# A change to a kernel

A Trainium2 kernel in Tile. Each change is traced through the code before it is run; then its result is given, and at the end why.

## The inputs

From the reference program:

~~~python
D_MODEL = 1024
BATCH = 1
SEQ = 1024
DEPTH = 1
MIX_W = D_MODEL // 2
NSA_HEAD_DIM = 64
NSA_HEADS = MIX_W // NSA_HEAD_DIM
NSA_KV_GROUPS = 2
NSA_HPG = NSA_HEADS // NSA_KV_GROUPS
NSA_KV_W = NSA_KV_GROUPS * NSA_HEAD_DIM
NSA_CMP_BLOCK = 32
NSA_CMP_STRIDE = 16
NSA_CMP_HIDDEN = 256
NSA_SEL_BLOCK = 64
NSA_N_SEL = 16
NSA_WINDOW = 512
Q_BLOCK = 128
NSA_IN = MIX_W + 6 * NSA_KV_W + 3 * NSA_HEADS
RWKV_HEAD_DIM = 64
RWKV_HEADS = MIX_W // RWKV_HEAD_DIM
RWKV_DECAY_RANK = 64
RWKV_AAA_RANK = 64
RWKV_GATE_RANK = 128
RWKV_VRES_RANK = 32
RWKV_LN_EPS = 64e-5
RWKV_IN = 3 * MIX_W + RWKV_DECAY_RANK + RWKV_AAA_RANK + RWKV_GATE_RANK
GDN_HEAD_DIM = 128
GDN_HEADS = MIX_W // GDN_HEAD_DIM
GDN_CONV = 4
GDN_CHUNK = 64
GDN_IN = 4 * MIX_W + 2 * GDN_HEADS
GATE_IN = 3 * D_MODEL
D_IN = NSA_IN + RWKV_IN + GDN_IN + GATE_IN
D_FF = 4 * D_MODEL
EPS = 1e-6
NEG = -1e30
FORCE = 1e4
kernel_name = 'hybrid_nsa_rwkv7_gdn_block'
_first_inputs = setup_inputs
~~~

The reference program's inputs, by name, type and shape:

~~~text
x: float32 [1, 1024, 1024]
norm_mix_g: float32 [1, 1024]
w_in: float32 [1, 1024, 8224]
nsa_q_norm: float32 [1, 64]
nsa_k_norm: float32 [1, 3, 64]
nsa_cmp_pos: float32 [1, 2, 32, 64]
nsa_cmp_w1: float32 [1, 2, 2048, 256]
nsa_cmp_w2: float32 [1, 2, 256, 64]
rwkv_mu: float32 [1, 1792]
rwkv_w0: float32 [1, 512]
rwkv_w_up: float32 [1, 64, 512]
rwkv_a0: float32 [1, 512]
rwkv_a_up: float32 [1, 64, 512]
rwkv_g_up: float32 [1, 128, 512]
rwkv_k_k: float32 [1, 512]
rwkv_k_a: float32 [1, 512]
rwkv_r_k: float32 [1, 512]
rwkv_ln_w: float32 [1, 512]
rwkv_ln_b: float32 [1, 512]
rwkv_v0: float32 [0, 512]
rwkv_vres_down: float32 [0, 1024, 32]
rwkv_vres_up: float32 [0, 32, 512]
gdn_conv_w: float32 [1, 4, 1536]
gdn_a_log: float32 [1, 4]
gdn_dt_bias: float32 [1, 4]
gdn_norm_w: float32 [1, 128]
w_branch: float32 [1, 3, 512, 1024]
w_out: float32 [1, 1024, 1024]
norm_ffn_g: float32 [1, 1024]
w_ff1: float32 [1, 1024, 4096]
w_ff2: float32 [1, 4096, 1024]
~~~

## The kernel

This version passes the check below. Parts that the changes do not touch are left out, as marked.

~~~python
import math
from collections import deque
from contextlib import ExitStack
import concourse.bass as bass
import concourse.tile as tile
from concourse import mybir
from concourse.masks import make_identity
from concourse._compat import with_exitstack
F32 = mybir.dt.float32
F32R = mybir.dt.float32r
BF16 = mybir.dt.bfloat16
AF = mybir.ActivationFunctionType
OP = mybir.AluOpType
# ... lines 14 to 16 left out
P = 128
S = 1024
D = 1024
# ... lines 20 to 71 left out
        self.tc, self.nc, self.time = tc, tc.nc, 0.0
        self.last = self.anchor = None
        self.dense = False
    def matmul(self, out, lhsT, rhs, **kw):
        m, n = lhsT.free_size(), out.free_size()
        if lhsT.dtype == F32:
            self.time += (2 * n + 64 if m <= 64 else 4 * max(n, P)) / 2400
        else:
            self.time += max(n, 64) / 2400
        return self.note(self.nc.tensor.matmul(out, lhsT=lhsT, rhs=rhs, **kw))
    def transpose(self, out, x, ident):
        self.time += (0.04 if x.free_size() <= 64 else 0.109)
        return self.note(self.nc.tensor.transpose(out, x, ident))
# ... lines 85 to 91 left out
class Block:
    def __init__(self, ctx, tc, a, out):
        self.ctx, self.tc, self.nc, self.a, self.out = ctx, tc, tc.nc, a, out
        self.te = Tensor(tc)
        self.jobs, self.waiting, self.tasks = [], deque(), []
# ... lines 97 to 106 left out
    def tl(self, tag, bufs, shape=None, dt=F32, name=None):
        return self.wk.tile(shape or [P, 512], dt, name=name or tag, tag=tag, bufs=bufs)
    def mps(self, tag="m", bufs=2):
        return self.psm.tile([P, 512], F32, name="mps", tag=tag, bufs=bufs)
    def task(self, gen, order, when=None):
        t = Task(gen, order, when)
        self.tasks.append(t)
        return t
# ... lines 115 to 118 left out
    def dense_step(self):
        if self.current is None:
# ... lines 121 to 123 left out
            elif len(self.waiting) > self.keep:
                j = Task(self.fill(*self.waiting.popleft()), 0)
# ... lines 126 to 128 left out
        at = self.tc.cur_priority
        self.tc.cur_priority = at + self.delta
        self.te.dense, self.te.anchor = True, self.te.last
        self.current.step(lambda: self.te.time)
        self.te.dense = False
# ... lines 134 to 137 left out
    def run(self, until):
        now = lambda: self.te.time
        while not until():
            if self.owed > 0.64 and self.dense_step():
                self.owed -= 0.64
                continue
            can = [t for t in self.tasks if t.when is None or t.when()]
            due = [t for t in can if t.ready <= now()]
            if due:
                t = min(due, key=lambda t: t.order)
                at = now()
                self.te.fresh = None
                t.step(now)
                self.te.last = self.te.fresh or self.te.last
                self.owed = min(self.owed + self.share * (now() - at), 2.0)
                if t.done:
                    self.tasks.remove(t)
            elif self.dense_step():
                self.owed = max(self.owed - 0.64, 0.0)
            else:
                assert can, "no task can go on"
                self.te.time = min(t.ready for t in can)
# ... lines 160 to 162 left out
    def constants(self):
        nc, c, a = self.nc, self.const, self.a
        self.ident = c.tile([P, P], F32, name="ident")
# ... lines 166 to 175 left out
        at = 0
# ... lines 177 to 191 left out
        ps = self.mps("d")
# ... lines 193 to 206 left out
        raw = pool.tile([P, kt, cols], F32, name="wraw", tag="wraw", bufs=raws)
        nc.sync.dma_start(out=raw, in_=src.rearrange("(k p) c -> p k c", p=P))
        hi = pool.tile([P, kt, cols], F32R, name="whi", tag="whi", bufs=bufs)
# ... lines 210 to 220 left out
    def mm3_steps(self, ps, w, m, rhs, n, kt, k0=0, kts=None):
# ... lines 222 to 229 left out
    def norm_T(self, xs, gain, hi, lo, pool, psum, bufs):
        nc = self.nc
        xn = []
        for x in xs:
            sq = pool.tile([P, D], F32, name="nsq", tag="nsq", bufs=bufs)
# ... lines 235 to 251 left out
        for half in range(2):
# ... lines 253 to 261 left out
        ps = {half: self.psf.tile([P, 512], F32, name="fps") for half in halves}
# ... lines 263 to 314 left out
    def flip(self, ps, x, n=4):
# ... lines 316 to 367 left out
        for half in range(2):
            nc.scalar.activation(out=wa[half][0:64], in_=wa[half][0:64], func=AF.Tanh)
            nc.scalar.activation(out=gd[half], in_=gd[half], func=AF.Sigmoid)
        self.mark = mark = [0] * 8 + [9, 9, 9]
# ... lines 372 to 398 left out
    def _rwkv_unit(self, u, jobs, rkv, wa, gd, consts, shared):
        nc, col, a = self.nc, self.col, self.a
        pp, q = u // 4, u % 4
        hf, t0 = q // 2, q % 2 * 256
        mark = self.mark
# ... lines 404 to 423 left out
        tt, ts, stt = nc.vector.tensor_tensor, nc.vector.tensor_scalar, nc.vector.scalar_tensor_tensor
# ... lines 425 to 454 left out
        sq = ta("sq")
# ... lines 456 to 462 left out
        for x in range(2):
            ts(out=pr(k2)[:, x], in0=pr(av)[:, x], scalar1=1.0, scalar2=one("rwkv_k_a", x), op0=OP.subtract, op1=OP.mult)
        stt(out=pr(k2), in0=pr(k2), scalar=1.0, in1=k, op0=OP.add, op1=OP.mult)
# ... lines 466 to 469 left out
        for x, t in enumerate((k2, kk)):
            for h in range(2):
                tt(out=BK[HH[h], :, :, 1 - (x ^ h)], in0=ch2(t)[HH[h]], in1=ch2(WI)[HH[h]], op=OP.mult)
        mark[u] = 1
        yield LAT[1]
        yield lambda: mark[u - 1] >= 3
        ps = ps_tile()
        for i in range(4):
            two = slice(i * P, i * P + P)
            self.te.matmul(ps[:, 2 * i:2 * i + 2], lhsT=sq[:, two], rhs=sums[:, 4], start=True, stop=True)
# ... lines 480 to 485 left out
        ts(out=n2[:, 0:8], in0=n2[:, 0:8], scalar1=EPS, scalar2=None, op0=OP.add)
# ... lines 487 to 490 left out
        for i in range(2):
            m = lambda y, n: gmask[n, y, None, None, :].to_broadcast([n.stop - n.start, 2, 2, 64])
            for h in range(2):
# ... lines 494 to 502 left out
                tt(out=G[i][:, :, :, h], in0=pv[:, :, :, 1], in1=m(0, slice(0, P)), op=OP.mult)
                yield LAT[2]
        nc.gpsimd.tensor_tensor(out=LTc, in0=LTc, in1=n2[:, 0:8, None].to_broadcast([P, 8, 64]), op=OP.mult)
# ... lines 506 to 510 left out
        KB, VS = (self.tl(n, KVBUF, [P, 2, 4, 2, 64]) for n in ("KB", "VS"))
        for e in range(2):
            pv = self.flip(ps_tile(), lambda c: BK[:, e, c].rearrange("p x t -> p (x t)"))
            nc.scalar.copy(KB[:, e], pv)
            yield LAT[4]
        pv = self.flip(ps_tile(), lambda i: v[:, i // 2, t0 + i % 2 * P:t0 + i % 2 * P + P])
        for h in range(2):
            for c in range(2):
                copy = nc.scalar.copy if h else nc.vector.tensor_copy
                copy(VS[HH[1 - h], :, c::2, h], pv[HH[c], :, h].rearrange("p (e i) j -> p e i j", e=2))
        yield LAT[4]
        mark[u] = 2
        yield lambda: mark[u - 1] >= 3
# ... lines 524 to 526 left out
        nc.gpsimd.tensor_tensor(out=ch(L16), in0=LTc, in1=m16[:, None, :].to_broadcast([P, 8, 64]), op=OP.mult)
        def mm8(lhs, rhs, tag):
            ps = ps_tile(tag, 1)
            for c in range(8):
                x = slice(c * 64, c * 64 + 64)
                for h in HH:
                    self.te.matmul(ps[h, x], lhsT=lhs[h, x], rhs=rhs[h, x], start=True, stop=True)
            return ps
        mark[u] = 2.5
        yield LAT[12]
        ps = mm8(L16, T16, "i")
        X = L16
        nc.scalar.copy(X, ps)
        yield LAT[6]
        ps = mm8(U16, X, "i")
        tt(out=T16, in0=ps, in1=T16, op=OP.add)
        T32 = T16
        yield LAT[6]
        yield lambda: mark[u - 2] >= 5
        U64 = self.tl("U64", 2)
        pv = self.flip(ps_tile("i", 1), lambda i: T32[:, i * P:(i + 1) * P])
        for h in range(2):
            for c in range(2):
                copy = nc.scalar.copy if h else nc.vector.tensor_copy
                copy(ch(U64)[HH[h], c::2], pv[HH[c], :, h])
        X32 = wk.tile([P, 8, 32], F32, name="X32", tag="X32", bufs=1)
        UC, TC = ch(U64), ch(T32)
        ps = ps_tile("i", 1).rearrange("p (c t) -> p c t", t=32)
# ... lines 555 to 557 left out
        nc.scalar.copy(X32[32:64], ps[32:64, 0:8])
        nc.vector.tensor_copy(X32[96:P], ps[96:P, 0:8])
        yield LAT[6]
        ps = ps_tile("i", 1).rearrange("p (c t) -> p c t", t=32)
# ... lines 562 to 564 left out
        nc.scalar.copy(UC[0:32, :, 32:64], ps[0:32, 0:8])
        nc.vector.tensor_copy(UC[64:96, :, 32:64], ps[64:96, 0:8])
        mark[u] = 3
        yield lambda: mark[u - 1] >= 5
# ... lines 569 to 572 left out
        for c in range(4):
            g, ag = (t[c // 2][:, :, c % 2] for t in (G, AG))
            kb, vs = KB[:, :, c], VS[:, :, c]
            if c == 2:
                yield lambda: mark[u - 1] >= 6
                vb = self.tl("vb", 1)
                for h in range(2):
                    o = HH[1 - h]
                    bonus = n2[o, 8:16].rearrange("p (x c) -> p x c", x=2)[:, :, :, None]
                    nc.gpsimd.tensor_tensor(out=ch2(vb)[HH[h]], in0=VS[o, :, :, h], in1=bonus.to_broadcast([64, 2, 4, 64]), op=OP.mult)
                mark[u] = 4
# ... lines 584 to 592 left out
            for h in range(2):
                o = HH[h]
                nc.gpsimd.tensor_tensor(out=Zw[o], in0=vs[o, :, h], in1=wcx[o, :, c, None].to_broadcast([64, 2, 64]), op=OP.mult)
# ... lines 596 to 605 left out
            for h in range(2):
                o = HH[h]
                tt(out=vs[o, :, h], in0=pv[o, 1], in1=n2x[o, :, c, None].to_broadcast([64, 2, 64]), op=OP.mult)
            yield LAT[9]
            for x, h, o in heads:
                self.te.matmul(pv[o, 2, x], lhsT=kb[:, x, h], rhs=vs[:, x, h], start=True, stop=True)
            if c < 3:
                for x, h, o in heads:
                    stt(out=VS[o, x, c + 1, h], in0=pv[o, 2, x], scalar=wcx[o, x, c:c + 1], in1=Zw[o, x], op0=OP.mult, op1=OP.add)
            else:
                Z = wk.tile([P, 2, 64], F32, name="Z0", tag="Z0", bufs=3)
                for x in range(2):
                    stt(out=Z[:, x], in0=pv[:, 2, x], scalar=wcx[:, x, c:c + 1], in1=Zw[:, x], op0=OP.mult, op1=OP.add)
# ... lines 619 to 623 left out
        nc.scalar.copy(Y, psy)
        mark[u] = 5
# ... lines 626 to 629 left out
        nc.vector.tensor_reduce(out=st[:, 0], in_=Yc, axis=AX, op=OP.add)
        ts(out=st[:, 0], in0=st[:, 0], scalar1=1.0 / 64, scalar2=None, op0=OP.mult)
        bc = lambda ap: ap[:, :, None].to_broadcast([P, 8, 64])
        bl = lambda i: ln[:, i, :, None, :].to_broadcast([P, 2, 4, 64])
        tt(out=Yc, in0=Yc, in1=bc(st[:, 0]), op=OP.subtract)
        y2 = t3("yg")
        nc.scalar.activation(out=y2, in_=Y, func=AF.Square)
        nc.vector.tensor_reduce(out=st[:, 1], in_=ch(y2), axis=AX, op=OP.add)
        nc.scalar.activation(out=st[:, 2], in_=st[:, 1], func=AF.Sqrt, scale=1.0 / 64, bias=self.epsln)
        nc.vector.reciprocal(st[:, 2], st[:, 2])
        tt(out=Yc, in0=Yc, in1=bc(st[:, 2]), op=OP.mult)
        tt(out=ch2(Y), in0=ch2(Y), in1=bl(0), op=OP.mult)
        nc.gpsimd.tensor_tensor(out=ch2(Y), in0=ch2(Y), in1=bl(1), op=OP.add)
        nc.gpsimd.tensor_tensor(out=Y, in0=Y, in1=vb, op=OP.add)
        ps = ps_tile("o", 1)
# ... lines 645 to 647 left out
        nc.scalar.copy(gg, ps)
# ... lines 649 to 654 left out
        nc.sync.dma_start(out=self.o_spill["b"][2 * pp:2 * pp + 2, :, q * 256:q * 256 + 256].rearrange("x p t -> p x t"), in_=pr(gg))
        mark[u] = 6
    def small_cols(self):
# ... lines 658 to 667 left out
        for half in range(2):
            ps = self.mps("d")
            n = slice(half * 512, half * 512 + 512)
# ... lines 671 to 674 left out
            nc.scalar.copy(ab[:, n], ps[:64])
        ps = self.mps("d").rearrange("p (s y c) -> p s y c", y=2, c=32)
        for st in range(NST):
            self.te.transpose(ps[:, st].rearrange("p y c -> p (y c)"), ab[:, st * P:(st + 1) * P], self.ident[:64, :64])
        for t, c in ((gates, slice(0, 24)), (self.gab, slice(24, 32))):
            nc.vector.tensor_copy(t, ps[:, :, 0, c])
            nc.vector.tensor_tensor(out=t, in0=ps[:, :, 1, c], in1=t, op=OP.add)
# ... lines 682 to 703 left out
    def gdn_small(self):
        nc, a, c1 = self.nc, self.a, self.const
        tt, ts, stt = nc.vector.tensor_tensor, nc.vector.tensor_scalar, nc.vector.scalar_tensor_tensor
# ... lines 707 to 710 left out
        tl = lambda name: c1.tile([P, 8, 4], F32, name=name)
        x, e, z, z2, p = (self.tl(n, 1, [P, 8, 4]) for n in ("g_x", "g_e", "g_z", "g_z2", "g_p"))
        bc = lambda ap: ap[:, None, :].to_broadcast([P, 8, 4])
        tt(out=x, in0=self.gab[:, :, 0:4], in1=bc(hc[:, 1]), op=OP.add)
        ts(out=e, in0=x, scalar1=-1.0, scalar2=None, op0=OP.mult)
        tt(out=e, in0=x, in1=e, op=OP.max)
        nc.scalar.activation(out=e, in_=e, func=AF.Exp, scale=-1.0)
        ts(out=z, in0=e, scalar1=2.0, scalar2=None, op0=OP.add)
        nc.vector.reciprocal(z, z)
        tt(out=z, in0=z, in1=e, op=OP.mult)
        tt(out=z2, in0=z, in1=z, op=OP.mult)
        ts(out=p, in0=z2, scalar1=1.0 / 19, scalar2=None, op0=OP.mult)
        for k in range(8, 0, -1):
            stt(out=p, in0=p, scalar=1.0 / (2 * k + 1), in1=z2, op0=OP.add, op1=OP.mult)
        stt(out=p, in0=p, scalar=1.0, in1=z, op0=OP.add, op1=OP.mult)
        ts(out=x, in0=x, scalar1=0.0, scalar2=None, op0=OP.max)
        stt(out=x, in0=p, scalar=2.0, in1=x, op0=OP.mult, op1=OP.add)
# ... lines 728 to 732 left out
    def gdn_decay(self):
        nc, c1, g = self.nc, self.wk, self.g_g
        tt = nc.vector.tensor_tensor
        tl = lambda name: c1.tile([P, 8, 4], F32, name=name)
        ps = self.mps()
# ... lines 738 to 745 left out
        tt(out=self.ekl, in0=self.gam[:, 1], in1=self.gam[:, 0], op=OP.subtract)
        ps = self.mps()
        self.te.transpose(ps[:32, :P], self.gam[:, 0].rearrange("p s h -> p (s h)"), self.ident)
# ... lines 749 to 753 left out
    def gdn(self):
# ... lines 755 to 761 left out
        tt, ts, stt = nc.vector.tensor_tensor, nc.vector.tensor_scalar, nc.vector.scalar_tensor_tensor
        def raw_tile(ct):
            raw = self.tl("graw", 2, [P, S + 3])
            nc.gpsimd.memset(raw[:, 0:3], 0.0)
            def take(ps, half):
                nc.scalar.copy(raw[:, 3 + half * 512:515 + half * 512], ps)
            yield from self.proj_T(GD0 + ct * P, take)
            return raw
        def conv(ct, out):
            raw = yield from raw_tile(ct)
            acc = self.tl("gacc", 2, [P, S])
            ts(out=acc, in0=raw[:, 0:S], scalar1=cw[:, ct:ct + 1], scalar2=None, op0=OP.mult)
            for t in range(1, 4):
                stt(out=acc, in0=raw[:, t:t + S], scalar=cw[:, t * 12 + ct:t * 12 + ct + 1], in1=acc, op0=OP.mult, op1=OP.add)
            nc.scalar.activation(out=out, in_=acc.rearrange("p (s t) -> p s t", t=P), func=AF.Silu)
        self.mark = mark = [0] * 8 + [9, 9, 9]
        kqs = {}
        def key(h):
            kqs[h] = self.tl("KQ", 2, [P, NST, 2, P])
            yield from conv(4 + h, kqs[h][:, :, 0, :])
        def value(h):
            vn = self.tl("gv", 2, [P, S])
            yield from conv(8 + h, vn.rearrange("p (s t) -> p s t", t=P))
            return vn
        def gate(h):
            zr = yield from raw_tile(12 + h)
# ... lines 788 to 791 left out
        for h in range(4):
            free = lambda h=h: h < 2 or mark[2 * h - 3] >= 6
            jobs.append([self.job(key(h), free), self.job((lambda h: (yield from conv(h, kqs[h][:, :, 1, :])))(h), free),
                         self.job(value(h), free), self.job(gate(h), free)])
        shared = {}
        units = [self.task(self._gdn_unit(u, jobs[u // 2], kqs, shared), u,
                           lambda u=u: mark[u - 1] >= 2 and mark[u - 3] >= 5) for u in range(8)]
        self.finish(*units)
    def _gdn_norms(self, h, KQ):
        nc = self.nc
        tt, ts = nc.vector.tensor_tensor, nc.vector.tensor_scalar
        ps = self.mps()
        sq = self.tl("gacc", 2, [P, S], name="gsq")
        nc.scalar.activation(out=sq.rearrange("p (s t) -> p s t", t=P), in_=KQ[:, :, 1, :], func=AF.Square)
        for st in range(NST):
            self.te.matmul(ps[:, st:st + 1], lhsT=sq[:, st * P:(st + 1) * P], rhs=self.ones[:, 0:1], start=True, stop=True)
# ... lines 808 to 811 left out
        ts(out=nq, in0=nq, scalar1=float(P) ** -0.5, scalar2=None, op0=OP.mult)
        ts(out=neg, in0=self.eg[:, 0, :, h], scalar1=-1.0, scalar2=None, op0=OP.mult)
        tt(out=egnq, in0=self.eg[:, 0, :, h], in1=nq, op=OP.mult)
# ... lines 815 to 817 left out
    def _gdn_unit(self, u, jobs, kqs, shared):
        nc, mark = self.nc, self.mark
        h, hf = u // 2, u % 2
        tt, ts, stt = nc.vector.tensor_tensor, nc.vector.tensor_scalar, nc.vector.scalar_tensor_tensor
        mps, wk = self.mps, self.wk
# ... lines 823 to 833 left out
        s4 = slice(hf * 4, hf * 4 + 4)
        bc4 = lambda ap: ap[:, :, None].to_broadcast([P, 4, P])
        Dm = self.tl("gD", 2)
        for i, st in enumerate(S4):
            stt(out=Dm[:, i * P:(i + 1) * P], in0=row[:, i * P:(i + 1) * P], scalar=self.gam[:, 0, st, h:h + 1], in1=self.triN,
                op0=OP.subtract, op1=OP.min)
        nc.scalar.activation(out=Dm, in_=Dm, func=AF.Exp)
        Ds = self.tl("gDs", 2)
        nc.gpsimd.tensor_tensor(out=r4(Ds), in0=r4(Dm), in1=self.triS[:, None, :].to_broadcast([P, 4, P]), op=OP.mult)
# ... lines 843 to 847 left out
        for j in range(2):
            ps = mps()
# ... lines 850 to 854 left out
            tt(out=dg, in0=pv[:, :, 0], in1=self.ident[:, None, :].to_broadcast([P, 2, P]), op=OP.mult)
            j2 = slice(2 * j, 2 * j + 2)
            nc.vector.tensor_reduce(out=n2[:, j2], in_=dg, axis=AX, op=OP.add)
            ts(out=n2[:, j2], in0=n2[:, j2], scalar1=EPS, scalar2=None, op0=OP.add)
            nc.vector.reciprocal(bn2[:, j2], n2[:, j2])
            tt(out=bn2[:, j2], in0=bn2[:, j2], in1=self.beta[:, hf * 4 + 2 * j:hf * 4 + 2 * j + 2, h], op=OP.mult)
            ts(out=nbn2[:, j2], in0=bn2[:, j2], scalar1=-1.0, scalar2=None, op0=OP.mult)
            for e in range(2):
                x = slice((2 * j + e) * P, (2 * j + e + 1) * P)
                stt(out=LT[:, x], in0=pv[:, e, 0], scalar=nbn2[:, 2 * j + e:2 * j + e + 1], in1=Ds[:, x], op0=OP.mult, op1=OP.mult)
            y = slice(2 * j * P, (2 * j + 2) * P)
# ... lines 866 to 873 left out
        for dst, src, sc in ((Vn, lambda st: vn[:, st * P:(st + 1) * P], inv_n),
                             (Kg, lambda st: KQ[:, st, 0, :], self.ekl[:, s4, h])):
            ps = mps()
            for i, st in enumerate(S4):
                self.te.transpose(ps[:, i * P:(i + 1) * P], src(st), self.ident)
            tt(out=r4(dst), in0=r4(ps), in1=bc4(sc), op=OP.mult)
            yield GLAT[4]
        mark[u] = 2
        def mm4(lhs, rhs):
            ps = mps("i", 1)
            for i in range(4):
                x = slice(i * P, (i + 1) * P)
                if rhs is None:
                    self.te.transpose(ps[:, x], lhs[:, x], self.ident)
                else:
                    self.te.matmul(ps[:, x], lhsT=lhs[:, x], rhs=rhs[:, x], start=True, stop=True)
            return ps
        yield lambda: mark[u - 1] >= 3
        X = self.tl("gX", 1)
        nc.gpsimd.tensor_tensor(out=r4(X), in0=r4(LT), in1=self.gm[:, None, :].to_broadcast([P, 4, P]), op=OP.mult)
        yield GLAT[5]
        nc.scalar.copy(X, mm4(X, T))
        yield GLAT[6]
        tt(out=T, in0=mm4(U, X), in1=T, op=OP.add)
        yield GLAT[6]
        nc.scalar.copy(U, mm4(T, None))
        L4, T4, U4 = r4(LT), r4(T), r4(U)
        x4 = lambda n: wk.tile([P, 4, n], F32, name="gXb", tag=f"gX{n}", bufs=1)
        i4 = lambda n: mps("i", 1).rearrange("p (x t) -> p x t", t=n)
        X, ps = x4(32), i4(32)
# ... lines 904 to 907 left out
        nc.scalar.copy(X[32:64], ps[32:64, 0:4])
        nc.vector.tensor_copy(X[96:P], ps[96:P, 0:4])
        yield GLAT[6]
        ps = i4(32)
        for i in range(4):
            for j in (0, 64):
                d = slice(j + 32, j + 64)
# ... lines 915 to 917 left out
        nc.scalar.copy(U4[0:32, :, 32:64], ps[0:32, 0:4])
        nc.vector.tensor_copy(U4[64:96, :, 96:P], ps[64:96, 0:4])
        yield GLAT[6]
        X, ps = x4(64), i4(64)
        for i in range(4):
            self.te.matmul(ps[64:P, i], lhsT=L4[0:64, i, 64:P], rhs=T4[0:64, i, 0:64], start=True, stop=True)
        nc.scalar.copy(X[64:P], ps[64:P, 0:4])
        yield GLAT[6]
        ps = i4(64)
        for i in range(4):
            self.te.matmul(ps[0:64, i], lhsT=X[64:P, i], rhs=U4[64:P, i, 64:P], start=True, stop=True)
        nc.scalar.copy(U4[0:64, :, 64:P], ps[0:64, 0:4])
        mark[u] = 3
        yield lambda: mark[u - 1] >= 5 and mark[u - 2] >= 6
# ... lines 932 to 934 left out
        for i, st in enumerate(S4):
            x = slice(i * P, (i + 1) * P)
            ps = mps("c", 1)
            self.te.matmul(ps[:, 0:P], lhsT=KQ[:, st, 0, :], rhs=Z, start=True, stop=True)
            xh = wk.tile([P, P], F32, name="gxh", tag="gxh", bufs=2)
            stt(out=xh, in0=ps[:, 0:P], scalar=neg[:, st:st + 1], in1=Vn[:, x], op0=OP.mult, op1=OP.add)
# ... lines 941 to 943 left out
            ts(out=yb, in0=ps[:, P:2 * P], scalar1=bn2[:, i:i + 1], scalar2=None, op0=OP.mult)
# ... lines 945 to 947 left out
            stt(out=Zn, in0=Z, scalar=self.eg[:, 1, st, h:h + 1], in1=ps[:, 2 * P:3 * P], op0=OP.mult, op1=OP.add)
            py = mps("y", 1)
# ... lines 950 to 953 left out
            stt(out=O[:, x], in0=py[:, P:2 * P], scalar=nq[:, st:st + 1], in1=a1, op0=OP.mult, op1=OP.add)
            Z = Zn
            yield GLAT[8]
        mark[u] = 5
        shared[h][-1] = Z
        sq = self.tl("go2", 1)
        nc.scalar.activation(out=sq, in_=O, func=AF.Square)
        st_ = wk.tile([P, 2, 4], F32, name="gs2", tag="gs2", bufs=2)
        nc.vector.tensor_reduce(out=st_[:, 0], in_=r4(sq), axis=AX, op=OP.add)
        nc.scalar.activation(out=st_[:, 1], in_=st_[:, 0], func=AF.Sqrt, scale=1.0 / P, bias=self.eps)
        nc.vector.reciprocal(st_[:, 1], st_[:, 1])
        tt(out=r4(O), in0=r4(O), in1=bc4(st_[:, 1]), op=OP.mult)
        yield GLAT[9]
        yield lambda: jobs[3].done and mark[u - 1] >= 6
        zs = jobs[3].result
        ps = mps("o", 1)
        for i in range(4):
            self.te.transpose(ps[:, i * P:(i + 1) * P], O[:, i * P:(i + 1) * P], self.ident)
        oc = self.tl("go2", 1, name="goc")
        T_ = slice(hf * 512, hf * 512 + 512)
        stt(out=oc, in0=ps, scalar=self.col["gdn_norm_w"][:, 0:1], in1=zs[:, T_], op0=OP.mult, op1=OP.mult)
        nc.sync.dma_start(out=self.o_spill["c"][h, :, T_], in_=oc)
        mark[u] = 6
    def nsa_consts(self):
        nc, a, c1 = self.nc, self.a, self.const
        self.identb = self.tl("identb", 1, [P, P], BF16)
        nc.gpsimd.tensor_copy(self.identb, self.ident)
# ... lines 981 to 999 left out
        self.qg = self.tl("qg", 1, [P, 1])
        nc.gpsimd.tensor_scalar(out=self.qg, in0=self.col["nsa_q_norm"], scalar1=SC, scalar2=None, op0=OP.mult)
        self.kg = self.tl("kg", 1, [P, 3, 64])
        nc.gpsimd.dma_start(out=self.kg, in_=a["nsa_k_norm"][0].partition_broadcast(P))
    def head_rms(self, x, n, g, gain, outs, sq, tag):
        nc = self.nc
        tt = nc.vector.tensor_tensor
        st = self.wk.tile([P, g], F32, name="hst", tag="hst" + tag, bufs=1)
        nc.scalar.activation(out=sq, in_=x, func=AF.Square)
        nc.vector.tensor_reduce(out=st[:n], in_=sq, axis=AX, op=OP.add)
        nc.scalar.activation(out=st[:n], in_=st[:n], func=AF.Sqrt, scale=1.0 / 64, bias=self.eps[:n])
        nc.vector.reciprocal(st[:n], st[:n])
        tt(out=sq, in0=x, in1=st[:n, :, None].to_broadcast([n, g, 64]), op=OP.mult)
        for o in outs:
            tt(out=o, in0=sq, in1=gain[:n, None, :].to_broadcast([n, g, 64]), op=OP.mult)
    def nsa(self):
        tc = self.tc
        self.run(lambda: len(self.waiting) < 3 * KT and self.current is None)
# ... lines 1018 to 1024 stand in the diff
        with tc.tile_pool(name="nsap", bufs=1, reuse_waits="tile") as wk:
            self.wk = wk
            prep = [self.task(self._nsa_kv(br, half, K2, V2), br * 2 + half)
                    for br, (K2, V2) in enumerate(((K2s, V2s), (K2w, V2w))) for half in range(2)]
            prep.append(self.task(self._nsa_compress(K2c, V2c), 4))
            self.finish(*prep)
        with tc.tile_pool(name="nsaw", bufs=1, reuse_waits="tile") as wk:
            self.wk = wk
            self._nsa_attn(K2s, K2w, V2s, V2w, K2c, V2c)
        self.wk = outer
    def norm64(self, x, gain, tag, out=None):
        nc = self.nc
        sq = self.tl(tag + "sq", 1)
        nc.scalar.activation(out=sq, in_=x, func=AF.Square)
        ps = self.mps("pt", 2)
        for i in range(4):
            self.te.matmul(ps[:, 2 * i:2 * i + 2], lhsT=sq[:, i * P:(i + 1) * P], rhs=self.blk64, start=True, stop=True)
# ... lines 1042 to 1048 stand in the diff
        for i in range(4):
            self.te.matmul(ps[:, i * P:(i + 1) * P], lhsT=rb[:, i * P:(i + 1) * P], rhs=self.ident, start=True, stop=True)
        o = x if out is None else ps
        nc.vector.scalar_tensor_tensor(out=o, in0=x, scalar=gain, in1=ps, op0=OP.mult, op1=OP.mult)
        return o
    def _nsa_kv(self, br, half, K2, V2):
        nc = self.nc
        n = slice(half * 512, half * 512 + 512)
        kr = self.tl("kr", 4)
        nc.sync.dma_start(out=kr, in_=self.nsa_in[6 + 2 * br, :, n])
        vr = self.tl("vr", 4)
        nc.sync.dma_start(out=vr, in_=self.nsa_in[7 + 2 * br, :, n])
        yield NLAT[1]
        k = yield from self.norm64(kr, self.col["nsa_k_norm"][:, 1 + br:2 + br], "k", PSUM)
        for g in range(2):
            nc.scalar.copy(K2[0:64, g, n], k[g * 64:g * 64 + 64])
            nc.vector.tensor_tensor(out=K2[64:128, g, n], in0=k[g * 64:g * 64 + 64], in1=K2[0:64, g, n].bitcast(F32), op=OP.subtract)
        ps = self.mps("pt", 2)
        for i in range(4):
            self.te.transpose(ps[:, i * P:(i + 1) * P], vr[:, i * P:(i + 1) * P], self.ident)
        s = slice(4 * half, 4 * half + 4)
        pv = ps.rearrange("p (s g d) -> p s g d", s=4, g=2)
        nc.scalar.copy(V2[:, s, :, 0:64], pv)
        nc.vector.tensor_tensor(out=V2[:, s, :, 64:128], in0=pv, in1=V2[:, s, :, 0:64].bitcast(F32), op=OP.subtract)
    def _nsa_compress(self, K2c, V2c):
        nc, a = self.nc, self.a
        tt, ts = nc.vector.tensor_tensor, nc.vector.tensor_scalar
        pr = self.tl("posr", 1, [64, 64])
        nc.gpsimd.dma_start(out=pr, in_=a["nsa_cmp_pos"][0].rearrange("j l d -> (j l) d"))
        pos2 = self.tl("pos2", 1, [P, 2, 16])
        ps = self.mps("pt", 2)
        self.te.transpose(ps[:64, :64], pr, self.ident[:64, :64])
# ... lines 1081 to 1087 stand in the diff
            nc.sync.dma_start(out=kT[0:64], in_=src)
            nc.sync.dma_start(out=kT[64:128, :, 0:S - 16], in_=src[:, :, 16:S])
            w1 = self.tl("cw1", 1, [P, 16, 256])
            w1v = a["nsa_cmp_w1"][0, x].rearrange("(l d) c -> d l c", d=64)
            for q in range(2):
                nc.sync.dma_start(out=w1[0:64, q * 8:q * 8 + 8], in_=w1v[:, q * 8:q * 8 + 8])
                nc.sync.dma_start(out=w1[64:128, q * 8:q * 8 + 8], in_=w1v[:, 16 + q * 8:24 + q * 8])
            w2 = self.tl("cw2", 2, [P, 2, 64])
            nc.sync.dma_start(out=w2, in_=a["nsa_cmp_w2"][0, x].rearrange("(k p) c -> p k c", p=P))
            yield NLAT[2]
            hp = self.mps("o", 1)
            for l in range(16):
                xl = self.tl("xl", 3, [P, 2, 63])
                (nc.vector if l % 2 else nc.gpsimd).tensor_scalar(
                    out=xl, in0=kT[:, :, l:l + 16 * 62 + 1:16], scalar1=pos2[:, x, l:l + 1], scalar2=None, op0=OP.add)
                self.te.matmul(hp[:126, :256], lhsT=xl.rearrange("p g c -> p (g c)"), rhs=w1[:, l, :], start=(l == 0), stop=(l == 15))
                yield NLAT[3]
            hid = self.tl("hid", 1, [126, 256])
            nc.scalar.activation(out=hid, in_=hp[:126, :256], func=AF.Silu)
            yield NLAT[4]
            ps = self.mps("pt", 2)
            for t in range(2):
                self.te.transpose(ps[:, t * 126:t * 126 + 126], hid[:, t * P:(t + 1) * P], self.ident[:126, :126])
# ... lines 1111 to 1113 left out
            ps = self.mps("pt", 2)
# ... lines 1115 to 1119 left out
            if x == 0:
                kn = self.tl("kn", 1, [64, 2, 64])
                sq = self.tl("knq", 1, [64, 2, 64])
                nc.vector.memset(kn, 0.0)
                nc.vector.tensor_copy(kn[:63], pv)
                self.head_rms(kn[:63], 63, 2, self.kg[:, 0], [kn[:63]], sq[:63], "c")
                yield NLAT[4]
                ps = self.mps("pt", 2)
                self.te.transpose(ps[:, 0:64], kn.rearrange("p g d -> p (g d)"), self.ident[:64, :64])
                for g in range(2):
                    src = ps[g * 64:g * 64 + 64, 0:64]
                    nc.scalar.copy(K2c[0:64, g], src)
                    tt(out=K2c[64:128, g], in0=src, in1=K2c[0:64, g].bitcast(F32), op=OP.subtract)
            else:
# ... lines 1134 to 1184 stand in the diff
        for lo in range(0, L, 512):
            n = min(512, L - lo)
            m = [(n - P, self.mtri)] if lo + n == L else []
            segs[1].append((lo, K2s[:, g, lo:lo + n], n, m))
        for lo in range(W0, W1, 512):
            n = min(512, W1 - lo)
            m = [(n - P, self.mtri)] if lo + n == W1 else []
            if lo == W0 and qb >= 4:
                m = m + [(0, self.mtail)]
            segs[2].append((1024 + lo - W0, K2w[:, g, lo:lo + n], n, m))
        segs[0].append((1664, K2c[:, g, :], 64, [(0, self.mcmp[:, qb])]))
        st = self.wk.tile([P, 5, 3], F32, name="ast", tag="ast", bufs=4)
        mx, sm, mx2, sm2 = st[:, 0], st[:, 1], st[:, 2], st[:, 3]
        for b, pieces in enumerate(segs):
# ... lines 1199 to 1206 stand in the diff
                nc.vector.tensor_reduce(out=(mx if i == 0 else mx2)[:, b:b + 1], in_=ps[:, :n], axis=AX, op=OP.max, negate=True)
                tiles.append(ps)
            if len(pieces) == 2:
                tt(out=mx[:, b:b + 1], in0=mx[:, b:b + 1], in1=mx2[:, b:b + 1], op=OP.min)
            for i, (c, keys, n, masks) in enumerate(pieces):
                nc.scalar.activation(out=Pt[:, c:c + n], in_=tiles[i][:, :n], func=AF.Exp, bias=mx[:, b:b + 1],
                                     accum_out=(sm if i == 0 else sm2)[:, b:b + 1])
            if len(pieces) == 2:
                tt(out=sm[:, b:b + 1], in0=sm[:, b:b + 1], in1=sm2[:, b:b + 1], op=OP.add)
            yield NLAT[7]
        r = st[:, 4]
        nc.vector.reciprocal(r, sm)
        tt(out=r, in0=r, in1=self.gs[:, qb, H * 3 + 0:H * 3 + 3], op=OP.mult)
        if qb == 0:
            tt(out=r[:, 0:1], in0=r[:, 0:1], in1=self.rowok, op=OP.mult)
        for b in range(3):
            c = segs[b][0][0]
            n = sum(x[2] for x in segs[b])
# ... lines 1225 to 1273 stand in the diff
        T = slice(hf * 512, hf * 512 + 512)
        tt, stt = nc.vector.tensor_tensor, nc.vector.scalar_tensor_tensor
        pool = lambda name: tc.tile_pool(name=name, bufs=1, reuse_waits="tile", side=("right", "left")[hf])
        div = lambda: TDIV[hf] if self.tasks else TDIV[1]
        def load(src, kt, cols):
            return self.load_w(src, kt, cols, wp, wbufs, TRAW[hf], div())
        with pool("tacc") as ap, pool("tw") as wp:
            acc = ap.tile([P, 4, D], F32, name="acc")
            for st in range(4):
                nc.sync.dma_start(out=acc[:, st], in_=a["x"][0, T.start + st * P:T.start + (st + 1) * P, :])
            def accum(lhs, w_rows, k0, c0):
                ws = [load(w_rows[(k0 + j) * P:(k0 + j + 2) * P, c0:c0 + 512], 2, 512) for j in (0, 2)]
                for st in range(4):
                    m = slice(st * P, (st + 1) * P)
                    ps = psum()
                    for k in range(4):
                        (wh, wl), j = ws[k // 2], k % 2
                        self.te.matmul(ps, lhsT=lhs[0](k0 + k)[:, m], rhs=wh[:, j, :], start=(k == 0), stop=False)
                        self.te.matmul(ps, lhsT=lhs[0](k0 + k)[:, m], rhs=wl[:, j, :], start=False, stop=False)
                        self.te.matmul(ps, lhsT=lhs[1](k0 + k)[:, m], rhs=wh[:, j, :], start=False, stop=(k == 3))
                        yield
                    tt(out=acc[:, st, c0:c0 + 512], in0=ps, in1=acc[:, st, c0:c0 + 512], op=OP.add)
            with pool("tm") as mp:
                mt = lambda n, dt=F32R, bufs=KT: mp.tile([P, 512], dt, name=n, tag="m" + n[-1], bufs=bufs)
                mh, ml, m = [], [], [mt("ms", F32, KT + 1) for _ in range(KT)]
                with pool("to") as op:
                    for b in range(3):
                        oh, ol = [], []
                        for k in range(4):
                            raw = op.tile([P, 512], F32, name="or", tag="gin", bufs=3)
                            nc.sync.dma_start(out=raw, in_=self.o_spill["abc"[b]][k, :, T])
# ... lines 1305 to 1307 left out
                            oh.append(hi)
                            ol.append(lo)
                        for dt in range(KT):
# ... lines 1311 to 1320 left out
                            stt(out=g if b else m[dt], in0=g, scalar=1.0, in1=ps, op0=OP.add, op1=OP.mult)
                            if b:
                                nc.gpsimd.tensor_tensor(out=m[dt], in0=m[dt], in1=g, op=OP.add)
                            if b == 2:
                                mh.append(mt("mh"))
                                ml.append(mt("ms", F32R, KT + 1))
                                nc.scalar.activation(out=mh[dt], in_=m[dt], func=AF.Copy, scale=0.5)
                                stt(out=ml[dt], in0=m[dt], scalar=0.5, in1=mh[dt].bitcast(F32), op0=OP.mult, op1=OP.subtract)
                lhs = tuple((lambda k, t=t: t[k]) for t in (mh, ml))
                for c0 in range(0, D, 512):
                    for k0 in range(0, KT, 4):
                        yield from accum(lhs, a["w_out"][0], k0, c0)
            with pool("th") as hp:
                h2 = tuple(hp.tile([P, KT, 512], F32R, name=n) for n in ("h2h", "h2l"))
# ... lines 1335 to 1337 left out
                with pool("tf") as fp:
                    G = 4
                    def up(ft):
# ... lines 1341 to 1354 left out
                        fs.append(self.split(hi, lo, r, FSPLIT))
                    fs, n = [], DFF // P
                    for g in range(0, n, G):
                        for ft in range(g and g + 1, min(g + G + 1, n)):
                            yield from up(ft)
                        now, fs = fs[:G], fs[G:]
                        lhs = (lambda k: now[k][0], lambda k: now[k][1])
                        for c0 in range(0, D, 512):
                            yield from accum(lhs, a["w_ff2"][0][g * P:(g + G) * P, :], 0, c0)
# ... lines 1364 to 1367 left out
    def scratch(self):
# ... lines 1369 to 1372 left out
        for C in (64, 128):
            self.inv_dram[C] = []
            for i in range(2):
# ... lines 1376 to 1381 left out
                self.inv_dram[C].append(ds)
    def build(self):
# ... lines 1384 to 1388 left out
        self.o_spill = {}
        for b in "abc":
            self.o_spill[b] = self.dram.tile([4, P, S], F32, name="o_" + b)
        self.gates = self.dram.tile([3 * KT, P, S], F32, name="gates")
        self.nsa_in = self.dram.tile([10, P, S], F32, name="nsa_in")
# ... lines 1394 to 1397 left out
        self.fpool = right("fpool")
# ... lines 1399 to 1405 left out
        self.waiting.extend((t * P, self.nsa_in[t]) for t in range(10))
# ... lines 1407 to 1434 left out
def kernel(**inputs):
    import numpy as _np
    import concourse.bacc as _bacc
    from concourse.bass_utils import run_bass_kernel_spmd as _run
# ... lines 1439 to 1449 left out
~~~

## The check

Each version is built for the chip and then run in the instruction-level simulator with its race detector on. The run must end, and the outputs must be finite and agree with the reference within bounds. A version can fail by a data race, a semaphore race, a deadlock, NaN or inf, wrong values, a read of memory that it has not written, or a refusal by the build. The simulator fills memory that was never written with NaN and refuses most reads of bytes that still belong to an earlier tile. Tile gives a tile its slot at its first write; tiles of one tag take their slots in the order in which the code first writes them, while other ready work may be reordered; a deadlock over slots is found when the kernel is built.

## Change 1, to the kernel above

~~~diff
--- before.py
+++ after.py
@@ -1018,7 +1018,7 @@
         K2s, K2w = (self.tl(n, 1, [P, 2, S], F32R) for n in ("K2s", "K2w"))
         V2s, V2w = (self.tl(n, 1, [P, NST, 2, P], F32R) for n in ("V2s", "V2w"))
         K2c = self.tl("K2c", 1, [P, 2, 64], F32R)
-        V2c = self.tl("V2c", 1, [64, 2, P], F32R)
+        V2c = self.tl("V2c", 1, [P, 2, P], F32R)
         self.nsa_consts()
         self.share, self.delta, self.keep = NBESIDE
         outer = self.wk
@@ -1042,7 +1042,7 @@
         r = self.tl("r64", 2, [P, 8])
         nc.scalar.activation(out=r, in_=ps[:, 0:8], func=AF.Sqrt, bias=self.eps)
         nc.vector.reciprocal(r, r)
-        rb = self.tl(tag + "rb", 1)
+        rb = self.tl("qsq" if tag == "q" else tag + "rb", 1, name=tag + "rb")
         nc.gpsimd.tensor_copy(rb.rearrange("p (x d) -> p x d", d=64), r[:, :, None].to_broadcast([P, 8, 64]))
         yield NLAT[0]
         ps = self.mps("pt", 2)
@@ -1081,7 +1081,7 @@
         pv = ps[:64, :64].rearrange("d (j l) -> d j l", j=2)
         nc.vector.tensor_copy(pos2[0:64], pv[:, :, 0:16])
         nc.vector.tensor_copy(pos2[64:128], pv[:, :, 16:32])
-        ts(out=V2c, in0=self.ident[:64, None, :].to_broadcast([64, 2, P]), scalar1=0.0, scalar2=None, op0=OP.mult)
+        ts(out=V2c, in0=self.ident[:, None, :].to_broadcast([P, 2, P]), scalar1=0.0, scalar2=None, op0=OP.mult)
         for x in range(2):
             kT = self.tl("kT", 1, [P, 2, S])
             src = self.nsa_in[4 + x].rearrange("(g d) s -> d g s", g=2)
@@ -1134,51 +1134,53 @@
                 nc.scalar.copy(V2c[:63, :, 0:64], pv)
                 tt(out=V2c[:63, :, 64:128], in0=pv, in1=V2c[:63, :, 0:64].bitcast(F32), op=OP.subtract)
     def _nsa_attn(self, K2s, K2w, V2s, V2w, K2c, V2c):
-        self.mark = mark = [0] * 32 + [9, 9]
+        self.mark = mark = [0] * 16 + [9, 9]
         qs = {}
         def query(i):
-            half, hp = i // 4, i % 4
+            half, g, j = i // 4, i // 2 % 2, i % 2
             nc = self.nc
-            q = self.tl("q", 1)
-            nc.sync.dma_start(out=q, in_=self.nsa_in[hp, :, half * 512:half * 512 + 512])
+            q = self.tl("q", 1, [P, 2, 256])
+            t0 = half * 512 + j * 256
+            nc.sync.dma_start(out=q, in_=self.nsa_in[2 * g:2 * g + 2, :, t0:t0 + 256].rearrange("x p t -> p x t"))
             yield NLAT[5]
-            QH = self.tl("QH", 2, [P, 2, 512], F32R)
-            QL = self.tl("QL", 2, [P, 2, 512], F32R)
-            q = yield from self.norm64(q, self.qg, "q")
+            QH = self.tl("QH", 2, [P, 2, 2, 256], F32R)
+            QL = self.tl("QL", 2, [P, 2, 2, 256], F32R)
+            yield from self.norm64(q.rearrange("p x t -> p (x t)"), self.qg, "q")
             for e in range(2):
                 h = slice(e * 64, e * 64 + 64)
                 for x in (e, 1 - e):
-                    nc.scalar.copy(QH[x * 64:x * 64 + 64, e], q[h])
-                    nc.gpsimd.tensor_tensor(out=QL[x * 64:x * 64 + 64, e], in0=q[h], in1=QH[h, e].bitcast(F32), op=OP.subtract)
+                    o = slice(x * 64, x * 64 + 64)
+                    nc.scalar.copy(QH[o, :, e], q[h])
+                    nc.gpsimd.tensor_tensor(out=QL[o, :, e], in0=q[h], in1=QH[h, :, e].bitcast(F32), op=OP.subtract)
             yield NLAT[6]
             qs[i] = QH, QL
         units = []
-        for u in range(32):
-            if u % 4 == 0:
-                i = u // 4
-                self.task(query(i), u - 5, lambda i=i: i == 0 or ((i - 1) in qs and mark[4 * i - 5] >= 2))
+        for u in range(16):
+            if u % 2 == 0:
+                i = u // 2
+                self.task(query(i), u - 2, lambda i=i: i == 0 or ((i - 1) in qs and mark[2 * i - 3] >= 1))
             units.append(self.task(self._nsa_unit(u, qs, (K2s, K2w, K2c), (V2s, V2w, V2c)), u,
-                                   lambda u=u: u // 4 in qs and mark[u - 1] >= 1 and mark[u - 2] >= 2))
-        self.run(lambda: mark[15] >= 2)
+                                   lambda u=u: u // 2 in qs and mark[u - 1] >= 2))
+        self.run(lambda: mark[7] >= 2)
         self.end_mixed()
         self.finish(*units)
     def _nsa_unit(self, u, qs, K, V):
-        half, hp, qb = u // 16, u // 4 % 4, u // 16 * 4 + u % 4
-        g = hp // 2
-        QH, QL = qs[u // 4]
+        g, qb = u // 4 % 2, u // 8 * 4 + u % 4
+        t = slice(u % 2 * P, u % 2 * P + P)
+        QH, QL = qs[u // 2]
         Ps = []
-        for e in range(2):
-            Ps.append((yield from self._nsa_head(qb, g, 2 * hp + e, QH[:, e], QL[:, e], *K)))
+        for h in range(4):
+            lhs = (Q[:, h // 2, h % 2, t] for Q in (QH, QL))
+            Ps.append((yield from self._nsa_head(qb, g, 4 * g + h, *lhs, *K)))
         self.mark[u] = 1
-        yield lambda: self.mark[u - 1] >= 2
         yield NLAT[8]
-        yield from self._nsa_pv(qb, g, hp, Ps, *V)
+        yield from self._nsa_pv(qb, g, Ps, *V)
         self.mark[u] = 2
     def _nsa_head(self, qb, g, H, QH, QL, K2s, K2w, K2c):
         nc = self.nc
         tt, ts = nc.vector.tensor_tensor, nc.vector.tensor_scalar
-        qs = slice(qb % 4 * P, qb % 4 * P + P)
-        Pt = self.tl("P", 4, [P, 1728])
+        Pt = self.tl("P", 4, [P, 1792])
+        nc.gpsimd.memset(Pt[:, 1728:1792], 0.0)
         k0 = max(0, qb - 4)
         L, W0, W1 = (qb + 1) * P, k0 * P, (qb + 1) * P
         segs = [[], [], []]
@@ -1199,8 +1201,8 @@
             tiles = []
             for i, (c, keys, n, masks) in enumerate(pieces):
                 ps = self.mps("s", 3)
-                self.te.matmul(ps[:, :n], lhsT=QH[:, qs], rhs=keys, start=True, stop=False)
-                self.te.matmul(ps[:, :n], lhsT=QL[:, qs], rhs=keys, start=False, stop=not masks)
+                self.te.matmul(ps[:, :n], lhsT=QH, rhs=keys, start=True, stop=False)
+                self.te.matmul(ps[:, :n], lhsT=QL, rhs=keys, start=False, stop=not masks)
                 for j, (mo, m) in enumerate(masks):
                     w = m.shape[-1]
                     self.te.matmul(ps[:, mo:mo + w], lhsT=self.identb, rhs=m, start=False, stop=(j == len(masks) - 1))
@@ -1225,49 +1227,40 @@
             eng = nc.gpsimd if b in POOLB else nc.vector
             eng.tensor_scalar(out=Pt[:, c:c + n], in0=Pt[:, c:c + n], scalar1=r[:, b:b + 1], scalar2=None, op0=OP.mult)
         return Pt
-    def _nsa_pv(self, qb, g, hp, Ps, V2s, V2w, V2c):
+    def _nsa_pv(self, qb, g, Ps, V2s, V2w, V2c):
         nc = self.nc
         tt = nc.vector.tensor_tensor
         k0 = max(0, qb - 4)
-        blocks = [(kb * P, P, V2s[:, kb, g, :]) for kb in range(qb + 1)]
-        blocks += [(1024 + (kb - k0) * P, P, V2w[:, kb, g, :]) for kb in range(k0, qb + 1)]
-        blocks += [(1664, 64, V2c[:, g, :])]
-        po = self.mps("o", 1)[:, 0:256]
+        blocks = [(kb * P, V2s[:, kb, g, :]) for kb in range(qb + 1)]
+        blocks += [(1024 + (kb - k0) * P, V2w[:, kb, g, :]) for kb in range(k0, qb + 1)]
+        blocks += [(1664, V2c[:, g, :])]
+        po = self.mps("o", 1)
         last = len(blocks) - 1
-        todo = []
-        for b0 in range(0, len(blocks), 2):
-            bl = blocks[b0:b0 + 2]
+        todo = deque()
+        def product():
+            i, v, PH, PL = todo.popleft()
+            self.te.matmul(po, lhsT=v, rhs=PH, start=(i == 0), stop=False)
+            self.te.matmul(po, lhsT=v, rhs=PL, start=False, stop=(i == last))
+        for i, (c, v) in enumerate(blocks):
             ps = self.mps("pt", 2)
-            for j, (c, n, v) in enumerate(bl):
-                for e in range(2):
-                    self.te.transpose(ps[:n, (j * 2 + e) * P:(j * 2 + e + 1) * P], Ps[e][:, c:c + n], self.ident)
+            for h in range(4):
+                self.te.transpose(ps[:, h * P:(h + 1) * P], Ps[h][:, c:c + P], self.ident)
             PH = self.tl("PH", 3, [P, 512], F32R)
             PL = self.tl("PL", 3, [P, 512], F32R)
-            runs = []
-            for j, (c, n, v) in enumerate(bl):
-                if runs and runs[-1][2] == n:
-                    runs[-1][1] = (j + 1) * 256
-                else:
-                    runs.append([j * 256, (j + 1) * 256, n])
-            for x0, x1, n in runs:
-                nc.scalar.copy(PH[:n, x0:x1], ps[:n, x0:x1])
-                tt(out=PL[:n, x0:x1], in0=ps[:n, x0:x1], in1=PH[:n, x0:x1].bitcast(F32), op=OP.subtract)
-            todo.append((b0, bl, PH, PL))
+            nc.scalar.copy(PH, ps)
+            tt(out=PL, in0=ps, in1=PH.bitcast(F32), op=OP.subtract)
+            todo.append((i, v, PH, PL))
             if len(todo) == 2:
-                self._pv_mm(po, *todo.pop(0), last)
+                product()
             yield NLAT[9]
-        self._pv_mm(po, *todo.pop(0), last)
-        tmp = self.tl("otmp", 1, [64, 256])
+        product()
+        tmp = self.tl("otmp", 1, [64, 512])
         nc.scalar.copy(tmp, po[64:128])
-        oT = self.tl("oT", 2, [P, P])
+        oT = self.tl("oT", 1, [P, 2, P])
+        h4 = lambda ap: ap.rearrange("p (x e t) -> p x e t", x=2, e=2)
         for e in range(2):
-            tt(out=oT[e * 64:e * 64 + 64], in0=po[0:64, e * P:(e + 1) * P], in1=tmp[:, e * P:(e + 1) * P], op=OP.add)
-        nc.sync.dma_start(out=self.o_spill["a"][hp, :, qb * P:(qb + 1) * P], in_=oT)
-    def _pv_mm(self, po, b0, blocks, PH, PL, last):
-        for j, (c, n, v) in enumerate(blocks):
-            x = slice(j * 256, (j + 1) * 256)
-            self.te.matmul(po, lhsT=v, rhs=PH[:n, x], start=(b0 + j == 0), stop=False)
-            self.te.matmul(po, lhsT=v, rhs=PL[:n, x], start=False, stop=(b0 + j == last))
+            tt(out=oT[e * 64:e * 64 + 64], in0=h4(po[0:64])[:, :, e], in1=h4(tmp)[:, :, e], op=OP.add)
+        nc.sync.dma_start(out=self.o_spill["a"][2 * g:2 * g + 2, :, qb * P:(qb + 1) * P].rearrange("x p t -> p x t"), in_=oT)
     def tail(self, hf, wbufs):
         nc, a, tc = self.nc, self.a, self.tc
         psum = lambda: (self.pst or self.psf).tile([P, 512], F32, name="fps")
~~~

### Trace

1. The diff, in its order.
 - `V2c` grows from [64,2,P] to [P,2,P], F32R; bytes per partition stay 1024.
 - `norm64`: for tag "q", `rb` takes the tag `qsq` (bufs 1), which `sq` also uses.
 - The zeroing of `V2c` covers 128 partitions.
 - `_nsa_attn`: 16 units instead of 32; `q` [P,2,256], `QH`/`QL` [P,2,2,256]; new DRAM slices, marks and gates.
 - `_nsa_unit`: four heads per unit; indices `g, qb, t`.
 - `_nsa_head`: `Pt` [P,1792] plus a GpSimd memset of 1728:1792; `lhsT=QH` is used without the `qs` slice.
 - `_nsa_pv`: one block per trip, PSUM tag `o` at full 512 columns, tags `PH`, `PL`, `otmp`, `oT`; one store of two planes.

2. Do the indices agree? With u = half*8 + g*4 + (qb%4), `g = u // 4 % 2` and `qb = u // 8 * 4 + u % 4`. The query is `i = u // 2`, with half = i//4, g = i//2%2, j = i%2.
 - u=0: i=0, t0=0, t=0:128, qb=0.
 - u=7: i=3, half 0, g=1, j=1, t0=256, t=128:256, so tokens 384:512, qb=3.
 - u=10: i=5, half 1, g=0, j=1, t0=768, t=0:128, qb=6, token 768.
 - u=15: i=7, t0=768, t=128:256, token 896, qb=7.
 All agree.

3. Is the head layout consistent? `q[p, x, t]` comes from `nsa_in[2g+x]`, with partition e*64+d. `nc.scalar.copy(QH[o, :, e], q[h])` moves [64,2,256] to [64,2,256]. The x=e trip is first, so `QH[h, :, e]` is written before either `QL` subtraction reads it. The unit takes `Q[:, h // 2, h % 2, t]`: pair h//2, e = h%2, head 4g+h = 2(2g+x)+e. The generator `lhs` is consumed by `*lhs` at the call, while h is current. Both halves of the 128 partitions hold the same head, matching the hi/lo stack in `K2s`. Consistent.

4. `norm64` on the flattened view: chunks i=0..3 of 128 columns yield `ps[:, 2i:2i+2]`. `rb` has 8 groups of 64, and its chunks are multiplied by `ident` back into the same 512 columns. The arithmetic is per column, so the meaning of a column does not matter. With `out` None the result goes in place into `x`, the view of `q`; discarding the returned value therefore loses nothing, since `q[h]` reads the same bytes.

5. Can `qsq` deadlock or clobber? Order of first writes: sq(0), rb(0), sq(1), rb(1). The readers of sq are the four `blk64` matmuls, traced before rb's first write; rb's copy already depends on them through `ps` and `r`. The readers of rb are the four `ident` matmuls, traced before the next query, which starts only when `(i - 1) in qs`. Each holder's release depends only on earlier work. The `k` call keeps `krb`. Closed.

6. Query gating and `QH` (bufs 2): query i replaces query i-2, whose last unit is 2(i-2)+1 = 2i-3, and the gate is `mark[2 * i - 3] >= 1`, set after all heads of that unit are traced. i=1 reads mark[-1]=9; i=2 reads mark[1]; i=7 reads mark[11]. Unit 2i needs query i and `mark[2i-1] >= 2`; query i needs query i-1 and, of the units, only unit 2i-3. No cycle. Unit 0 reads mark[-1]=9.

7. `P` has 4 slots and one unit takes 4 tiles. Unit u+1 starts only after `mark[u] = 2`, when every transpose of unit u is traced. The first write is the memset, in head order. Its slot is freed by transposes that need slots of `pt`, `PH`, `PL` and `o`, none of which waits on a later `P` tile. Closed.

8. Is every byte of `Pt` that the transposes read written? Blocks: kb*128 for kb 0..qb covers 0:L. Window columns 1024+(kb-k0)*128 cover W1-W0, at most 5*128=640, ending at 1664. The last block is 1664:1792; the exp writes 1664:1728 and the memset writes the other 64 columns. qb=0: blocks 0, 1024, 1664, each written. qb=5: k0=1, six selected blocks and five window blocks to 1664. The scale step takes n=64 at 1664 and leaves the zeros alone. No NaN is transposed.

9. `V2c` rows: the tensor_scalar writes all 128 partitions with 0, then the `:63` copy and subtraction fill the real rows. Rows 63..127 are finite zeros times `PH` rows that are finite. The product over K=128 equals the old K=64 product. The F32R operands of this product are written by VectorE or ScalarE under that dtype.

10. `po` is [P,512] fp32 = 2048 bytes, exactly one bank. Start is at i==0 with `PH`, the rest without start, stop at i==last with `PL`. The transposes between them go to `pt` tiles in other banks, so they do not clear its bits; the Trainium skill's PSUM page limits a `first_mm` clear to the bank that is written. The `todo` queue holds at most two: for 3 blocks, product(0) follows append 1, product(1) follows append 2, and the final call does 2. Two live `PH` tiles plus one new one meet bufs 3. Units no longer overlap, so one `o` slot has one owner.

11. Evacuation: ScalarE copies `po[64:128]` to `tmp` [64,512]. `h4` views 512 as x=2, e=2, t=128, column (2x+e)*128+t, which is head h. `tt` has one PSUM input and one SBUF input, legal under the PSUM page's limit of one PSUM tensor input for VectorE. Output [64,2,128] fills oT for e=0 and e=1. The store puts oT[:, x] in plane 2g+x, partition e*64+d: the former `hp` plane.

12. DMA shapes: both new transfers keep SBUF partitions in dim 0 and permute only the DRAM side, as the DMA page demands. Tokens and planes partition `o_spill["a"]` without overlap: 16 units times 2 planes times 128 columns.

13. `self.run(lambda: mark[7] >= 2)`: units 0..7 are g 0 and 1 with qb 0..3, all planes of tokens 0:512, so the first tail half has its writes traced. The body of `end_mixed` is left out. Its former moment was unit 15 of 32, also the end of half 0.

14. Space per partition in `nsaw`: P +4*256 = +1024; otmp 1024 to 2048 = +1024; oT 2*512 to 1*1024 = 0; qrb -2048; q, QH, QL, PH, PL unchanged. Sum 0. `oT` with one slot waits for the preceding store, which nothing later blocks.

15. GpSimd touches only SBUF: memset of `Pt`, `rb`, and `QL` from `q` and `QH`. Legal. The dependencies between these and the transposes pass through tracked tiles.

16. Weighing: no step leaves an open fault. The riskiest new access is the transpose of `Pt[:, 1664:1792]` with the product over 128 rows of `V2c`; it is closed by `nc.gpsimd.memset(Pt[:, 1728:1792], 0.0)` and the full-height `ts(out=V2c, ...)`. The forecast is that the version passes, with small doubt over left-out lines and builder placement.

Verdict before the run: it passes the check (chance of passing: 89 in 100).

### Result

The version passed the check. It also gave the right result on a Trainium2 chip.

## Why change 1 passed

A near version deadlocked:

~~~text
DeadlockException: Deadlock detected!
Tile ksq_10020 (needed by I-10021, InstActivation from kernel.py::1038) is waiting for a slot of tag 'ksq' (without tag= or offset=, a tile's tag is its name) of pool 'nsap' (bufs=1); all of that tag's slots are held by qrb_10015.
Tile whi_10170 (needed by I-10172, InstTensorCopy from kernel.py::214) is waiting for a slot of tag 'whi' (without tag= or offset=, a tile's tag is its name) of pool 'fpool' (bufs=2); all of that tag's slots are held by whi_10057, whi_9986.
[cut]
~~~

From that version to this one:

~~~diff
--- before.py
+++ after.py
@@ -1043,5 +1043,5 @@
         nc.scalar.activation(out=r, in_=ps[:, 0:8], func=AF.Sqrt, bias=self.eps)
         nc.vector.reciprocal(r, r)
-        rb = self.tl(tag + "sq", 1, name="qrb")
+        rb = self.tl("qsq" if tag == "q" else tag + "rb", 1, name=tag + "rb")
         nc.gpsimd.tensor_copy(rb.rearrange("p (x d) -> p x d", d=64), r[:, :, None].to_broadcast([P, 8, 64]))
         yield NLAT[0]
~~~

The riskiest line is `rb = self.tl("qsq" if tag == "q" else tag + "rb", 1, name=tag + "rb")`. Sharing is safe only if no other `norm64` of that tag writes `sq` between the write of `rb` and its `ident` matmuls. `yield NLAT[0]` lies between them.

For "q", the query gate demands `(i - 1) in qs`, set after the whole `norm64` of query i-1, so two never interleave. The `sq` readers, the `blk64` matmuls, precede the write of `rb`.

For "k", four `_nsa_kv` tasks can interleave at that yield. The near version used `tag + "sq"` for both. Its message shows `ksq` wanted by an activation and held by `qrb_10015` (the name was "qrb" for every tag). Likely closing link: the first task's `ident` matmuls, which would free the slot, write a later tile of tag `pt`. That tile comes after the second task's first `pt` tile, whose matmuls need the waiting `ksq`.

Here `krb` is its own tag, and `ksq` is freed by matmuls traced before the yield. The rule comes from the code and Tile's slot order: a one-slot tag's holder must not need work queued behind the waiter.

The trace in hindsight. The forecast was right. Step 5 decided it: it named the serial query gate and the readers that free each holder of `qsq`. Its "The `k` call keeps `krb`" is true but does not say why that matters, namely the interleaved `_nsa_kv` tasks. Step 13 rested on `end_mixed`, whose body is left out; the pass settles that doubt in the simulator, and the right result on the chip was reported separately. The trace named no fault, and none appeared.

To carry over. When two tiles of a generator are put on one single-slot tag and a yield separates the second tile's write from its last read, check for each caller whether another instance can write that tag during the yield.
